# A change to a kernel

A Trainium2 kernel in raw Bass. Each change is traced through the code before it is run; then its result is given, and at the end why.

## The inputs

From the reference program:

~~~python
D_MODEL = 2048
BATCH = 1
SEQ = 256
DEPTH = 1
N_META = 16
BLOCK = 128
PAD = BLOCK - N_META
MIX_W = D_MODEL
GROUP_W = MIX_W // 4
SSM_W = GROUP_W
SSM_H = 16
SSM_G = SSM_W // SSM_H
SSM_P = 64
ML_HEADS = 4
ML_DH = GROUP_W // ML_HEADS
ML_CONV = 4
FX_HEADS = 4
FX_DH = GROUP_W // FX_HEADS
POOL_WINDOWS = (2, 4, 8, 16)
POOL_GW = GROUP_W // len(POOL_WINDOWS)
D_FF = 4 * D_MODEL
EPS = 1e-6
NEG = -1e30
IN_SPLIT = (SSM_W, GROUP_W, GROUP_W, GROUP_W, GROUP_W, ML_HEADS, ML_HEADS, GROUP_W, GROUP_W, GROUP_W, FX_HEADS, GROUP_W)
IN_COLS = sum(IN_SPLIT)
F32 = jnp.float32
_first_inputs = first_inputs
_narrow_inputs = first_inputs
DEPTH_2 = 2
MLA_HEADS = 8
MLA_NOPE_DIM = 128
MLA_ROPE_DIM = 64
MLA_V_DIM = 128
Q_LORA_RANK = 512
KV_LORA_RANK = 256
MLA_WIDTH = MLA_HEADS * MLA_V_DIM
RET_HEADS = 8
RET_QK_DIM = 128
RET_V_DIM = 128
RET_WIDTH = RET_HEADS * RET_V_DIM
RET_CHUNK = 128
MIX_WIDTH = MLA_WIDTH + RET_WIDTH
D_FF_2 = 4 * D_MODEL
Q_BLOCK = 128
def setup_inputs(seed=0):
    out = dict(first_inputs(seed))
    for name, value in second_inputs(seed + 1).items():
        if name != "x":
            out[name + "_2"] = value
    return out
def setup_inputs(seed=0):
    import zlib
    import numpy as np
    out = dict(_drawn_inputs(seed))
    spreads = {}
    factors = {'attn_norm_2': 8.0,
     'q_norm_2': 8.0,
     'kv_norm_2': 8.0,
     'w_uq_2': 4.157,
     'beta_attn_2': 64.0,
     'beta_ret_2': 8.0,
     'mlp_norm_2': 8.0,
     'final_norm_2': 7.726}
    for name, (base, spread) in spreads.items():
        noise = np.random.default_rng([zlib.crc32(name.encode()), seed]).standard_normal(out[name].shape)
        drawn = base * np.exp(spread * noise) if base else spread * noise
        out[name] = __import__('jax').numpy.asarray(drawn.astype(out[name].dtype))
    for name, factor in factors.items():
        out[name] = (out[name] * factor).astype(out[name].dtype)
    return out
~~~

## The kernel

This version passes the check below. Parts that the changes do not touch are left out, as marked.

~~~python
import math
from contextlib import ExitStack
import numpy as np
import concourse.bass as bass
from concourse import mybir
F32 = mybir.dt.float32
F32R = mybir.dt.float32r
I32 = mybir.dt.int32
ALU = mybir.AluOpType
ACT = mybir.ActivationFunctionType
AX = mybir.AxisListType
P = 128
D = 2048
KD = D // P
CHUNKS = D // 512
SEQ = 256
RT = SEQ // P
# ... lines 18 to 28 left out
DH = 128
TAPS = 4
SSM_G, SSM_H, SSM_P = 32, 16, 64
ST = SSM_G * SSM_P // P
# ... lines 33 to 45 left out
V_PRE_MIX, V_PRE_FFN, V_LAM_RE, V_LAM_IM, V_LOG_DT, V_D, V_GLU_B, V_CONV, V_ML_G, V_POOL = (
# ... lines 47 to 49 left out
V_ALL = V_LAYER + DEPTH2 * V_PER_LAYER
# ... lines 51 to 53 left out
def constants():
# ... lines 55 to 63 left out
    parts = dict(
        ident=np.eye(P),
# ... lines 66 to 73 left out
    at, place = 0, {}
    for name, a in parts.items():
        place[name] = (at, a.shape[1])
        at += a.shape[1]
    return np.concatenate(list(parts.values()), 1).astype(np.float32), place
# ... lines 79 to 85 stand in the diff
    heads=dict(tT=16, evT=16, sc=16, wr=8, dS=16, nb=8, pr=8, xp=8, pt=8, vv=16, oo=8, gn=8, evR=8, oq=8, mls=5),
    mixed=dict(grc=1, gsq=1, slu=1, ret=1, msum=1, mx=1, mla=1, tr=8, trhi=8, xt=8),
    add_o=dict(resid=CHUNKS), down=dict(quad=16, sth=128, stl=128, done=RT * CHUNKS - 2), add_ffn=dict(resid=CHUNKS))
# ... lines 89 to 97 left out
def mix_bank(r, n):
    return 4 * (n // 2) + 2 * r + n % 2
LAYER = ("pre_attn", "attn", "lora_norm", "rope", "heads", "mixed", "add_o", "pre_ffn", "up", "down", "add_ffn")
def column_groups():
    out, panel, done, ev = {}, 0, 0, 0
# ... lines 103 to 114 left out
def panel_width(p):
    g = GROUP[PANEL_OF[p][0]]
    return g["ks"] * sum(g["widths"])
# ... lines 118 to 127 left out
FIRST_BANKS, LAST_BANKS = range(0, 4), range(4, 8)
# ... lines 129 to 133 left out
    def stage(self, name):
        at = {}
        for k, steps in STAGES[name].items():
            n = self.n[k]
            at[k] = n
            self.n[k] = n + steps
        if "done" in at:
            at["chunks"], at["end"] = STAGES[name]["done"] + 1, 4 * self.n["quad"]
        return at
    def peek(self, name):
        n = dict(self.n)
        at = self.stage(name)
# ... lines 146 to 152 left out
def build(nc, A, out, place, n_const):
    with ExitStack() as ctx:
# ... lines 155 to 164 left out
        stage = sb("stage", [P, 4, 2 * SEQ], F32R)
        under_stage = nc.alloc_sbuf_tensor_at("under_stage", [P, 4 * 2 * SEQ], F32, offset=stage_at)
        x = sb("x", [P, RT, D])
        big = sb("big", [P, 16384])
# ... lines 169 to 172 left out
        cols = sb("cols", [P, V_ALL])
        def layer_cols(layer):
            return cols[:, V_LAYER + layer * V_PER_LAYER:V_LAYER + (layer + 1) * V_PER_LAYER]
        ss = sb("ss", [P, 24])
        ss_parts = ss[:, 16:24]
        rs = sb("rs", [P, 16])
        R_ATTN, R_Q, R_KV, R_MLA, R_FFN, R_POST = 0, 2, 4, 6, 8, 10
# ... lines 180 to 183 left out
        ident = const("ident")
        eps = const("eps")
        select = const("select").rearrange("p (h n) -> p h n", h=HEADS1)
        def carve(mem, at, *shape):
            n = int(np.prod(shape))
            v = mem[:, at:at + n]
            if len(shape) == 2:
                return v.rearrange("p (a b) -> p a b", a=shape[0])
            if len(shape) == 3:
                return v.rearrange("p (a b c) -> p a b c", a=shape[0], b=shape[1])
            return v
        hT = carve(big, 0, FF // P, SEQ)
        pT = carve(big, 0, 36, L)
        WORK = 36 * L
# ... lines 198 to 202 left out
        zb = carve(big, WORK + 1024, 2, ST, 32)
# ... lines 204 to 227 left out
        fine_c, fine_s = [carve(under_stage, ST * FINE * i, ST, FINE) for i in range(2)]
        coarse_c, coarse_s = [carve(under_stage, 2 * ST * FINE + ST * COARSE * i, ST, COARSE) for i in range(2)]
# ... lines 230 to 236 stand in the diff
        gain = small[:, :]
        proj = carve(big, 0, RT, W_IN2)
        qn = carve(big, RT * W_IN2, RT, HEADS2, DN + DR)
# ... lines 240 to 262 left out
        names = ["raw0", "raw1", "raw2", "raw3", "rawg0", "rawg1", "rawg2", "rawg3",
                 "ar", "bct", "bt", "bu", "bur", "cols", "cpy", "ct", "cv1", "cv2", "dS", "em", "evA",
                 "evD", "evT", "fe", "fin", "fl", "fmix", "fn", "fp", "fsc", "ft", "fv", "fx", "g1", "g2",
                 "g3", "g4", "g5", "gel", "gn", "gsh", "gst", "hi", "hn", "ld_cst", "ld_dt", "dtr", "ld_gain", "ld_gb",
                 "ld_pos", "ld_pw", "ld_rows", "ld_ssm", "ld_x", "ld_xm", "ld_xr", "lo", "mix", "mlx", "msc", "g3f", "fxs", "fxl", "pxs", "pxl", "sxs", "sxl", "mxs", "mxl",
# ... lines 268 to 274 stand in the diff
            return ps[0:rows, bank, at:at + n]
        def chunk_done(at, i):
            return (sig["pan"], at["end"]) if i == at["chunks"] - 1 else (sig["done"], at["done"] + i + 1)
        @block.sync
        def _(sp):
# ... lines 280 to 293 left out
            def square(w, rows0, c0):
                return w[rows0:rows0 + 512, c0].rearrange("(k p) n -> p k n", p=P)
# ... lines 296 to 359 left out
            def up(w1):
                Q = st.stage("up")["quad"]
                with sp.Fori(0, STAGES["up"]["quad"]) as g:
                    quad(Q + g, lambda u: square(w1, 512 * u, bass.ds(g * 512, 512)), tiled(4, 512))
# ... lines 364 to 404 left out
            for ready, count, r, c0, c1 in leaves:
                sp.wait_ge(sig[ready], count)
                sp.dma_start(out[0, r * P:(r + 1) * P, c0:c1], mo[:, r, c0:c1]).then_inc(sig["st_out"], 16)
            sp.wait_ge(sig["st_out"], 16 * (len(leaves) + 1))
        @block.tensor
        def _(pe):
            st = Steps()
            mm, tr = pe.matmul, pe.transpose
            def panel_rows(s, chunks, x_of, start, stop, at=0, bank_of=lambda r, n: 4 * r + n, free=None, done=False):
# ... lines 414 to 418 left out
                for r, n, part, w in order:
                    c0, width = chunks[n]
                    first = part == 0 and w is whi
# ... lines 422 to 425 left out
                    if done and part == 1 and (r, n) != (RT - 1, len(chunks) - 1):
                        last.then_inc(sig["done"], 1)
                return last
            def xT_of(k):
# ... lines 430 to 456 stand in the diff
                def group(Q, g4, bank, wait_tiles, first=False, between=None):
# ... lines 458 to 470 stand in the diff
                            for kk in range(4):
                                k = 4 * u + kk
                                c = kk * 512 + j * P
                                last = mm(psum(bank + j, SEQ), wlo[:, u % 2, c:c + P], xT[:, k, 0:SEQ],
                                          start=False, stop=k == KD - 1)
                            if u == 3 and j < 3:
                                last.then_inc(sig["tile"], 1)
# ... lines 478 to 483 stand in the diff
                    group(Q + 2 * i, at["upd"] + 8 * i, even, True)
                    group(Q + 2 * i + 1, at["upd"] + 8 * i + 4, odd, True)
                return at
            def down1(up_at):
                at = st.stage("down1")
                Q = at["quad"]
                chunks = [(n * 512, 512) for n in range(4)]
                def left(r, n):
                    pe.wait_ge(sig["upd"], up_at["upd"] + 57 + 4 * r + n)
                def four(Q, k4, start, stop):
                    for u in range(4):
                        need_panel(Q, u)
                        pe.wait_ge(sig["stl"], k4 + u + 1)
                        panel_rows(u % 2, chunks, lambda part, r: stage[:, u, part * SEQ + r * P:part * SEQ + (r + 1) * P],
                                   start and u == 0, stop and u == 3, free=left if start and u == 0 else None,
                                   done=stop and u == 3).then_inc(sig["pan"], 1)
                four(Q, at["stl"], True, False)
                with pe.Fori(1, 15) as i:
                    four(Q + i, at["stl"] + 4 * i, False, False)
                four(Q + 15, at["stl"] + 60, False, True)
# ... lines 504 to 506 left out
            tr(psum(0, P), colrow[0], ident).then_inc(sig["cpy"], 1)
            norm_at = st.stage("first_norm")
# ... lines 509 to 523 left out
            def project(q, after={}, first=False):
                for u in range(4):
# ... lines 526 to 535 left out
                    def low(j):
                        if j == 0:
                            need_panel(Q + q, u)
                        for kk in range(8):
                            k, c = 8 * half + kk, kk * 256 + j * P
                            last = mm(psum(j, L), wlo[:, u % 2, c:c + P], xT1[:, k, 0, :], start=False, stop=k == KD - 1)
                        if half and j == 0:
                            last.then_inc(sig["tile"], 1)
                        elif j:
                            last.then_inc(sig["pan"], 1)
# ... lines 546 to 748 left out
            def mix_panel(n, i, between=None):
# ... lines 750 to 753 left out
                for r in range(RT):
# ... lines 755 to 758 left out
                    for n2 in range(2):
# ... lines 760 to 768 left out
                        if i == 15 and (r, n2) != (1, 1):
                            last.then_inc(sig["done"], 1)
                last.then_inc(sig["pan"], 1)
            between = {3: lambda: ml_scores(1), 7: lambda: ml_scores(3), 8: lambda: ml_out(3)}
            then = {0: lambda: ml_scores(0), 2: lambda: ml_out(0), 4: lambda: ml_out(1), 5: lambda: ml_scores(2),
                    6: lambda: ml_out(2), 9: ml_in}
            pool_mix()
            for n, (kind, i) in enumerate(MIX_PANELS):
                need_panel(Q, n)
                if kind == "mix":
                    mix_panel(n, i, between.get(n))
                else:
                    glu_panel(n, i)
# ... lines 782 to 799 stand in the diff
                def panel(half, Q, u, k0, begin=False, end=False):
                    bank = first_bank if half == 0 else 4 - first_bank
# ... lines 802 to 808 left out
                    if end:
                        pe.wait_ge(sig["stl"], k0 + 2 * u + 2)
                        need_panel(Q, u)
                        for n in range(2):
                            for r in range(RT):
# ... lines 814 to 816 left out
                                if (n, r) != (1, RT - 1):
                                    last.then_inc(sig["done"], 1)
# ... lines 819 to 848 left out
            for layer in range(DEPTH2):
                st.enter()
# ... lines 851 to 857 stand in the diff
                P0 = 4 * at["quad"]
                lora, rope, heads, mixed = st.stage("lora_norm"), st.stage("rope"), st.stage("heads"), st.stage("mixed")
                add_o = st.stage("add_o")
                ffn = st.stage("pre_ffn")
# ... lines 862 to 864 left out
                def head_transposes(i):
# ... lines 866 to 874 left out
                    if 1 <= i < 8:
                        pe.wait_ge(sig["evR"], heads["evR"] + i)
# ... lines 877 to 893 left out
                def head_scores(i):
# ... lines 895 to 899 left out
                    t, bank = qkT, Y + 1
# ... lines 901 to 917 left out
                def head_values(i):
# ... lines 919 to 929 left out
                    if 1 <= i <= 8:
                        pe.wait_ge(sig["oq"], heads["oq"] + i)
# ... lines 932 to 939 left out
                def mix_turned(b):
                    if b == 0:
                        pe.wait_ge(sig["mla"], mixed["mla"] + 1)
                        pe.wait_ge(sig["pt"], heads["pt"] + 8)
                    elif b < 4:
                        pe.wait_ge(sig["xt"], mixed["xt"] + b)
# ... lines 946 to 949 left out
                def latents():
                    for r in range(RT):
                        evicted("lat", r, 1)
                    for n in range(3):
                        turn_tiles(lambda k, r: proj[:, r, k * P:(k + 1) * P], n, X + n)
                def between(p, pos):
                    q = 3 * (p - HEAD_PANEL) + pos
                    if (p, pos) == (0, 2) and layer:
# ... lines 958 to 963 stand in the diff
                        if q == mla_turn(i):
                            head_transposes(i)
# ... lines 966 to 983 left out
                    if (p, pos) == RET_MIX_TURN:
                        pe.wait_ge(sig["ret"], mixed["ret"] + 1)
# ... lines 986 to 994 left out
                def product(name, bank, x_of, free, ready=None):
# ... lines 996 to 1040 left out
                def of_xT(k, part, r):
                    return xT[:, k, part * SEQ + r * P:part * SEQ + (r + 1) * P]
                def of_stage(k, part, r):
                    return stage[:, k, part * SEQ + r * P:part * SEQ + (r + 1) * P]
                def of_ckv(k, part, r):
# ... lines 1046 to 1052 stand in the diff
                product("uq1", Y, of_stage, lambda r, n: evicted("rq", 0, r))
                product("kv0", X, of_ckv, after("uq0"))
# ... lines 1055 to 1063 left out
                def heads_left(r, n):
                    if (r, n) == (0, 0):
                        pe.wait_ge(sig["evT"], heads["evT"] + 16)
                        pe.wait_ge(sig["dS"], heads["dS"] + 16)
                        pe.wait_ge(sig["xt"], mixed["xt"] + 4)
                        pe.wait_ge(sig["oo"], heads["oo"] + 8)
                product("o0", Y, of_xT, heads_left, lambda i: pe.wait_ge(sig["xt"], mixed["xt"] + i + 1))
                product("o1", X, of_xT, lambda r, n: pe.wait_ge(sig["xt"], mixed["xt"] + 8))
                def last_tiles():
                    pe.wait_ge(sig["resid"], add_o["resid"] + CHUNKS)
# ... lines 1074 to 1077 left out
                def next_rows(u):
                    if u in (1, 2):
                        if u == 1:
                            pe.wait_ge(sig["resid"], add_ffn["resid"] + 2)
# ... lines 1082 to 1087 left out
        def _(act):
# ... lines 1089 to 1101 left out
            def first_panel(name, width=D):
                split(st.peek(name)["quad"], 0, width)
            def norm_hi(at, gains, banks=range(KD // 2), bank_of=lambda b: b):
                for b in banks:
                    act.wait_ge(sig["tr"], at["tr"] + b + 1)
                    for j in range(2):
# ... lines 1108 to 1114 stand in the diff
                       accum_out=ss[:, col + r:col + r + 1])
                def scales():
# ... lines 1117 to 1124 stand in the diff
                odd = 4 - even
                at = st.stage("up")
                Q, t0, u0 = at["quad"], at["tile"], at["upd"]
                def tiles(g, bank, first=False):
                    for j in range(4):
                        if j < 3:
                            act.wait_ge(sig["tile"], t0 + 3 * g + j + 1)
                        else:
                            act.wait_ge(sig["pan"], 4 * Q + 4 * g + 4)
                        if j >= 2 or not first:
                            act.wait_ge(sig["upd"], u0 + 4 * g + j - 1)
                        act.copy(up_lo[:, j % 2, :], psum(bank + j, SEQ, at=SEQ)).then_inc(sig["uph"], 1)
                quad(Q, D, then, begun=1)
                quad(Q + 1, D, {1: lambda: tiles(0, even, first=True), **extra})
                with act.Fori(1, 8) as i:
                    quad(Q + 2 * i, D, {1: lambda: tiles(2 * i - 1, odd)})
                    quad(Q + 2 * i + 1, D, {1: lambda: tiles(2 * i, even)})
                return lambda: tiles(15, odd)
            def down1(last_tiles):
                at = st.stage("down1")
                def four(i, between=None):
                    for u in range(4):
                        split(at["quad"] + i, u, D)
                        act.copy(stage[:, u, 0:SEQ], hT[:, bass.ds(i * 4 + u, 1), :].rearrange("p o n -> p (o n)"))\
                            .then_inc(sig["sth"], 1)
                        if u == 0 and between:
                            between()
                four(0, last_tiles)
                with act.Fori(1, STAGES["down1"]["quad"]) as i:
                    four(i)
                return at
            def square_chunks(r, chunks, bank_of, scale, done=None):
# ... lines 1157 to 1169 stand in the diff
            first = st.stage("first_norm")
            act.wait_ge(sig["ld_cst"], 16)
            root_table()
            parts = [("ld_x", x[:, 0, :], 0), ("ld_xm", xm, 2), ("ld_x1", x[:, 1, :], 1)]
# ... lines 1174 to 1181 left out
            last.then_inc(sig["ss"], 1)
            fn(rs[:, 12:13], eps, ACT.Exp)
            act.wait_ge(sig["rsr"], first["rsr"] + 1)
            fn(xm, xm, ACT.Copy, scale=rs[0:META, 2:3]).then_inc(sig["xmn"], 1)
            def rows_hi(k0, k1):
                act.wait_ge(sig["cols"], 1)
                for k in range(k0, k1):
                    act.wait_ge(sig["tr"], first["tr"] + k + 1)
# ... lines 1190 to 1361 left out
            fn(hst, hst, ACT.Sqrt, scale=1.0 / DH, bias=eps).then_inc(sig["msq"], 1)
# ... lines 1363 to 1365 left out
            for n in range(12, 20):
                panel(n)
                if n == 14:
                    root_table()
                    act.wait_ge(sig["pan"], 4 * Q + 13)
                    for r in range(RT):
# ... lines 1372 to 1378 stand in the diff
                act.wait_ge(sig["rot"], 1)
# ... lines 1380 to 1386 stand in the diff
            split(st.peek("attn")["quad"], 1, panel_width(1))
            def down(last_tiles, halfway=None):
# ... lines 1389 to 1409 left out
            for layer in range(DEPTH2):
# ... lines 1411 to 1413 left out
                Y = 4 - X
                pre, at = st.stage("pre_attn"), st.stage("attn")
# ... lines 1416 to 1419 left out
                def square(r, at_big, col):
                    fn(big[:, at_big + r * D:at_big + (r + 1) * D], x[:, r, :], ACT.Square,
                       accum_out=ss[:, col + r:col + r + 1])
# ... lines 1423 to 1435 left out
                def latent_squares():
# ... lines 1437 to 1439 left out
                    for r in range(RT):
                        fn(spare[:, 512 * r:512 * r + 512], proj[:, r, C_Q:C_KV], ACT.Square,
                           accum_out=ss[:, R_Q + r:R_Q + r + 1])
# ... lines 1443 to 1478 left out
                def mla_squares(g):
                    h0, h1 = SQUARED[g]
                    act.wait_ge(sig["oq"], heads["oq"] + h1)
                    for r in range(RT):
                        junk = up_lo[:, r, 0:(h1 - h0) * P].rearrange("p (h n) -> p h n", h=h1 - h0)
# ... lines 1484 to 1489 left out
                def ret_root():
                    act.wait_ge(sig["grc"], mixed["grc"] + 1)
                    fn(gstat[:, 2, :], meanvar[:, :, 1], ACT.Sqrt, bias=eps).then_inc(sig["gsq"], 1)
                def gates():
# ... lines 1494 to 1497 left out
                    last.then_inc(sig["slu"], 1)
                def slot(q):
# ... lines 1500 to 1515 left out
                    for b in range(4):
                        if q == mix_turn(b):
# ... lines 1518 to 1526 stand in the diff
                    if p + 1 == LAYER_PANELS:
                        first_panel("up")
                    elif p + 1 >= begun:
# ... lines 1530 to 1538 stand in the diff
                        latent_squares()
                    if p == 9:
# ... lines 1541 to 1547 left out
                    for pos in range(3):
# ... lines 1549 to 1552 left out
                        if pos == 1 and end:
                            if name == "lat":
                                act.wait_ge(sig["rsr"], pre["rsr"] + 1)
# ... lines 1556 to 1559 left out
                            if name == "uq0":
                                act.wait_ge(sig["rsr"], lora["rsr"] + 1)
# ... lines 1562 to 1593 left out
            def squares(r, part, c0, c1):
                return fn(big[:, 4096 + r * D + c0:4096 + r * D + c1], x[:, r, c0:c1], ACT.Square,
                          accum_out=ss_parts[:, 4 * r + part:4 * r + part + 1])
# ... lines 1597 to 1615 left out
        def _(dve):
            st = Steps()
            tt, ts, stt, copy = dve.tensor_tensor, dve.tensor_scalar, dve.scalar_tensor_tensor, dve.tensor_copy
            MUL, ADD, SUB = ALU.mult, ALU.add, ALU.subtract
# ... lines 1620 to 1628 left out
            def first_panel(name, width=D):
                split(st.peek(name)["quad"], 0, width)
            def norm_lo(at, gains, banks=range(KD // 2), bank_of=lambda b: b):
                for b in banks:
                    dve.wait_ge(sig["trhi"], at["trhi"] + b + 1)
                    for j in range(2):
                        k = 2 * b + j
                        last = stt(xT[:, k, SEQ:2 * SEQ], psum(bank_of(b), SEQ, at=SEQ * j), gains[:, k:k + 1],
                                   xT[:, k, 0:SEQ].bitcast(F32), MUL, SUB)
                    last.then_inc(sig["xt"], 1)
            def norm_scales(at, col, power, extra=None):
                dve.wait_ge(sig["ss"], at["ss"] + 1)
                pair = rs[:, col:col + RT]
                last = dve.reciprocal(pair, pair)
                if power == 2:
                    dve.drain()
                    last = tt(pair, pair, pair, MUL)
                last.then_inc(sig["rsr"], 1)
                if extra:
# ... lines 1648 to 1655 stand in the diff
                Q, h0 = at["quad"], at["uph"]
                def tiles(g, bank):
                    for j in range(4):
                        dve.wait_ge(sig["uph"], h0 + 4 * g + j + 1)
                        tt(up_lo[:, j % 2, :], psum(bank + j, SEQ), up_lo[:, j % 2, :], ADD)
                        dve.drain()
                        stt(hT[:, bass.ds(4 * g + j, 1), :].rearrange("p o n -> p (o n)"), up_lo[:, j % 2, :], 0.0,
                            up_lo[:, j % 2, :], ALU.max, MUL).then_inc(sig["upd"], 1)
                quad(Q, D, then, begun=1)
                quad(Q + 1, D, {1: lambda: tiles(0, even), **extra})
                with dve.Fori(1, 8) as i:
                    quad(Q + 2 * i, D, {1: lambda: tiles(2 * i - 1, odd)})
                    quad(Q + 2 * i + 1, D, {1: lambda: tiles(2 * i, even)})
                return lambda: tiles(15, odd)
            def down1(last_tiles):
                at = st.stage("down1")
                def four(i, between=None):
                    for u in range(4):
                        split(at["quad"] + i, u, D)
                        dve.wait_ge(sig["sth"], at["sth"] + 4 * i + u + 1)
                        tt(stage[:, u, SEQ:2 * SEQ], hT[:, bass.ds(i * 4 + u, 1), :].rearrange("p o n -> p (o n)"),
                           stage[:, u, 0:SEQ].bitcast(F32), SUB).then_inc(sig["stl"], 1)
                        if u == 0 and between:
                            between()
                four(0, last_tiles)
# ... lines 1681 to 1690 stand in the diff
                    return slice(n * 512, (n + 1) * 512)
                def scales(r):
                    s = rs[:, R_POST + r:R_POST + r + 1]
                    dve.wait_ge(sig["ss"], at["ss"] + r + 1)
                    dve.reciprocal(s, s)
                    dve.drain()
                    if scale:
# ... lines 1698 to 1722 stand in the diff
            first = st.stage("first_norm")
            dve.wait_ge(sig["ss"], first["ss"] + 1)
            dve.reciprocal(rs[:, 0:RT], rs[:, 0:RT])
            dve.reciprocal(rs[0:META, 2:3], rs[0:META, 2:3]).then_inc(sig["rsr"], 1)
            dve.drain()
            for c in (slice(0, D // 2), slice(D // 2, D)):
# ... lines 1729 to 1731 left out
                if c.start == 0:
                    dve.wait_ge(sig["cpy"], 1)
                    copy(cols[:, 0:P], psum(0, P)).then_inc(sig["cols"], 1)
            def rows_lo(k0, k1):
                for k in range(k0, k1):
                    dve.wait_ge(sig["trhi"], first["trhi"] + k + 1)
                    stt(xT1[:, k, 1, :], psum(4 + k % 4, L), cols[:, V_PRE_MIX + k:V_PRE_MIX + k + 1],
                        xT1[:, k, 0, :].bitcast(F32), MUL, SUB).then_inc(sig["xt"], 1)
# ... lines 1740 to 1981 left out
            def low(k0, source, high, done):
                dve.wait_ge(sig[high], 1)
                tt(xT[:, k0:k0 + 4, SEQ:2 * SEQ], source, xT[:, k0:k0 + 4, 0:SEQ].bitcast(F32), SUB).then_inc(sig[done], 1)
# ... lines 1985 to 2020 left out
            square = carve(big, WORK, 8, DH)
# ... lines 2022 to 2024 left out
            dve.tensor_reduce(hst, square, AX.X, ADD).then_inc(sig["mst"], 1)
# ... lines 2026 to 2032 left out
            for h in range(HEADS1):
                last = stt(pT[:, T_MO + h, tok], psum(6 + h // 2, SEQ, at=SEQ * (h % 2)), cols[:, V_ML_G + h:V_ML_G + h + 1],
                           pT[:, T_MO + h, tok], MUL, MUL)
# ... lines 2036 to 2043 stand in the diff
                dve.drain()
                for r in range(RT):
# ... lines 2046 to 2050 left out
            def rope_cosines():
                dve.wait_ge(sig["rota"], 1)
# ... lines 2053 to 2065 stand in the diff
                        i = n * RT + r
                        if i < 3:
                            dve.wait_ge(sig["done"], first + i + 1)
# ... lines 2069 to 2075 left out
                        if r:
                            last.then_inc(sig["resid"], 1)
                        elif final:
                            last.then_inc(sig["xf"], 1)
# ... lines 2080 to 2107 left out
            for layer in range(DEPTH2):
# ... lines 2109 to 2111 left out
                Y = 4 - X
                pre, at = st.stage("pre_attn"), st.stage("attn")
# ... lines 2114 to 2117 left out
                def low(p):
                    dve.wait_ge(sig["hi"], P0 + p + 1)
                    w = panel_width(p)
                    tt(wlo[:, p % 2, 0:w], raw[:, p % 4, 0:w], whi[:, p % 2, 0:w].bitcast(F32), SUB).then_inc(sig["lo"], 1)
# ... lines 2122 to 2214 left out
                def mla_scaled():
# ... lines 2216 to 2220 left out
                    last.then_inc(sig["mla"], 1)
                def slot(q):
# ... lines 2223 to 2242 left out
                    for b in range(4):
                        if q == mix_turn(b):
# ... lines 2245 to 2252 stand in the diff
                    end = i == GROUP[name]["n"] - 1
                    for pos in range(3):
# ... lines 2255 to 2258 left out
                        if pos == 0:
                            if p == RET_MIX_TURN[0] + 1:
                                norm_lo(mixed, lcol[:, V_BETA:V_BETA + KD], (4,), lambda b: X + b - 4)
                            if p + 1 == LAYER_PANELS:
                                first_panel("up")
                            elif p + 1 >= begun:
# ... lines 2265 to 2271 stand in the diff
                            if p == 10:
                                latents_lo()
# ... lines 2274 to 2327 left out
        def _(pool):
            st = Steps()
            tt, ts = pool.tensor_tensor, pool.tensor_scalar
            MUL, ADD, SUB = ALU.mult, ALU.add, ALU.subtract
            with nc.allow_non_contiguous_dma(reason="vectors and small blocks"):
# ... lines 2333 to 2403 left out
                pool.wait_ge(sig["prm_c"], 1)
                powers()
                pool.wait_ge(sig["tr"], STAGES["first_norm"]["tr"])
# ... lines 2407 to 2424 left out
                def gains(src):
                    pool.dma_start(gain, src.rearrange("o n -> (o n)").partition_broadcast(P)).then_inc(sig["ld_gain"], 16)
                pool.wait_ge(sig["yps"], ST // 2)
# ... lines 2428 to 2451 stand in the diff
                    tt(t2, x2, sin, MUL)
                    pool.drain()
# ... lines 2454 to 2529 left out
~~~

## The check

Each version is built for the chip and then run in the instruction-level simulator with its race detector on. The run must end, and the outputs must be finite and agree with the reference within bounds. A version can fail by a data race, a semaphore race, a deadlock, NaN or inf, wrong values, a read of memory that it has not written, or a refusal by the build. The simulator fills memory that was never written with NaN and refuses most reads of bytes that still belong to an earlier tile.

## Change 1, to the kernel above

~~~diff
--- before.py
+++ after.py
@@ -79,7 +79,7 @@
 NORM = dict(ss=1, rsr=1, tr=8, trhi=8, xt=8)
 STAGES = dict(
     first_norm=dict(ss=1, rsr=1, xn=2, tr=KD, trhi=KD, xt=KD), w_in1=dict(quad=10, tile=18, evA=36),
-    w_out=dict(quad=5, done=3), post=dict(sq=RT, ssum=RT, ss=RT, mo0=CHUNKS, mo1=2, resid0=CHUNKS, resid=CHUNKS),
+    w_out=dict(quad=5, done=3), post=dict(sq=RT * CHUNKS, ssum=RT, ss=RT, resid=CHUNKS),
     pre_ffn=NORM, up=dict(quad=16, tile=48, uph=64, upd=64), down1=dict(quad=16, sth=64, stl=64, done=RT * CHUNKS - 1),
     pre_attn=NORM, attn=dict(quad=16, done=31, evA=17, evD=17),
     lora_norm=dict(ss=1, rsr=1, tr=3, trhi=3, xt=3), rope=dict(rope=2),
@@ -230,7 +230,7 @@
         dbl = [carve(under_stage, 2 * ST * (FINE + COARSE) + ST * FINE // 2 * i, ST, FINE // 2) for i in range(4)]
         soft_f = carve(under_stage, 2 * ST * (FINE + COARSE), 2, L)
         mo = carve(big, 0, RT, D)
-        junk = big[:, 4096:6144]
+        junk = carve(big, 4096, RT, D)
         xm = big[0:META, 6144:8192]
         colrow = [carve(big, 8192, P), carve(big, WORK + 16 * L + 15 * ST, P)]
         dt_rows = big[V_LOG_DT:V_LOG_DT + ST, 8448:8450]
@@ -268,7 +268,7 @@
                  "msq", "mst", "mtr", "mx", "nb", "nh", "nv", "oo", "pan", "pl", "pm", "pr", "prm_a", "prm_b",
                  "pt", "pw", "resid", "rope", "rot", "rota", "sc", "sg", "sm", "ss", "st_out", "sth", "stl",
                  "tT", "tr", "trhi", "upd", "uph", "vev", "vtr", "vv", "wm", "wr", "xn", "xp",
-                 "xt", "gsq", "grc", "ret", "msum", "mla", "done", "rsr", "tile", "sq", "ssum", "yps", "yst", "yt", "prm_c", "s5rot", "yev", "ld_x1", "ld_cst2", "evG", "ld_rows2", "zeros", "cpy2", "rawh0", "rawh1", "rawh2", "rawh3", "xmn", "mo0", "mo1", "resid0", "zb", "zs", "xf", "fin0", "fin1", "evR", "oq", "mls", "slu"]
+                 "xt", "gsq", "grc", "ret", "msum", "mla", "done", "rsr", "tile", "sq", "ssum", "yps", "yst", "yt", "prm_c", "s5rot", "yev", "ld_x1", "ld_cst2", "evG", "ld_rows2", "zeros", "cpy2", "rawh0", "rawh1", "rawh2", "rawh3", "xmn", "zb", "zs", "xf", "fin0", "fin1", "evR", "oq", "mls", "slu"]
         sig = {n: ctx.enter_context(nc.semaphore(n)) for n in names}
         block = ctx.enter_context(nc.Block())
         def psum(bank, n=512, rows=P, at=0):
@@ -430,27 +430,32 @@
                 return lambda part, r: xT[:, k, part * SEQ + r * P:part * SEQ + (r + 1) * P]
             def need_panel(Q, u):
                 pe.wait_ge(sig["lo"], 4 * Q + u + 1)
-            def tile_banks(at, tile, ready):
-                for b in range(KD // 2):
-                    ready(b)
-                    for j in range(2):
-                        for r in range(RT):
-                            last = tr(psum(b, P, at=SEQ * j + P * r), tile(2 * b + j, r), ident)
-                    last.then_inc(sig["tr"], 1)
+            def turn_tiles(tile, b, bank):
+                for j in range(2):
+                    for r in range(RT):
+                        last = tr(psum(bank, P, at=SEQ * j + P * r), tile(2 * b + j, r), ident)
+                last.then_inc(sig["tr"], 1)
+            def x_tile(k, r):
+                return x[:, r, k * P:(k + 1) * P]
             def keep_busy(n):
                 for _ in range(n):
                     mm(psum(0, P), ident, ident, start=True, stop=True)
-            def norm(name, resid, mo0=None):
+            def turn_chunk(at, sums, n):
+                pe.wait_ge(sig["resid"], sums["resid"] + n + 1)
+                if n >= 2:
+                    pe.wait_ge(sig["xt"], at["xt"] + 2 * n - 2)
+                for b in (2 * n, 2 * n + 1):
+                    turn_tiles(x_tile, b, 4 + b % 4)
+            def norm(name, sums):
                 at = st.stage(name)
-                if mo0 is not None:
-                    pe.wait_ge(sig["mo0"], mo0 + 1)
-                    keep_busy(12)
-                tile_banks(at, lambda k, r: x[:, r, k * P:(k + 1) * P],
-                           lambda b: pe.wait_ge(sig["resid"], resid["resid"] + b // 2 + 1))
+                pe.wait_ge(sig["ssum"], sums["ssum"] + 1)
+                keep_busy(10)
+                for n in range(2):
+                    turn_chunk(at, sums, n)
                 return at
             def tiles_left(at):
                 return lambda r, n: pe.wait_ge(sig["xt"], at["xt"] + 4 * r + n + 1)
-            def up(norm_at, even=0, between=None):
+            def up(norm_at, even=0, between=None, chunk=None):
                 odd = 4 - even
                 at = st.stage("up")
                 Q = at["quad"]
@@ -458,13 +463,15 @@
                     for u in range(4):
                         pe.wait_ge(sig["hi"], 4 * Q + u + 1)
                         for j in range(4):
-                            if first:
+                            if first and not chunk:
                                 pe.wait_ge(sig["xt"], norm_at["xt"] + max(2 * u + 2, j + 1))
                             if u == 0 and wait_tiles:
                                 pe.wait_ge(sig["upd"], g4 + j - 7)
                             for kk in range(4):
                                 k = 4 * u + kk
                                 c = kk * 512 + j * P
+                                if first and chunk and j == 0 and kk % 2 == 0:
+                                    pe.wait_ge(sig["xt"], norm_at["xt"] + k // 2 + 1)
                                 mm(psum(bank + j), whi[:, u % 2, c:c + P], xT[:, k, :], start=k == 0, stop=False)
                         need_panel(Q, u)
                         for j in range(4):
@@ -478,6 +485,8 @@
                         last.then_inc(sig["pan"], 1)
                         if u == 0 and between:
                             between()
+                        if first and chunk and u < 2:
+                            chunk(u + 2)
                 group(Q, at["upd"], even, False, first=True, between=between)
                 group(Q + 1, at["upd"] + 4, odd, False)
                 with pe.Fori(1, 8) as i:
@@ -782,18 +791,11 @@
                 if n in then:
                     then[n]()
             sums = st.stage("post")
-            at = norm("pre_ffn", sums, sums["mo0"])
-            down1(up(at))
+            at = norm("pre_ffn", sums)
+            down1(up(at, chunk=lambda n: turn_chunk(at, sums, n)))
             sums = st.stage("post")
             steps = st.per_layer["resid"] - STAGES["add_o"]["resid"]
             assert steps == STAGES["post"]["resid"]
-            def turn_tiles(tile, b, bank):
-                for j in range(2):
-                    for r in range(RT):
-                        last = tr(psum(bank, P, at=SEQ * j + P * r), tile(2 * b + j, r), ident)
-                last.then_inc(sig["tr"], 1)
-            def x_tile(k, r):
-                return x[:, r, k * P:(k + 1) * P]
             def down(up_at, first_bank, halfway=None):
                 at = st.stage("down")
                 Q = at["quad"]
@@ -851,7 +853,7 @@
                 X = 4 * layer
                 Y = 4 - X
                 if layer == 0:
-                    pre = norm("pre_attn", dict(resid=sums["resid"]), sums["mo0"])
+                    pre = norm("pre_attn", sums)
                 else:
                     pre = st.stage("pre_attn")
                 at = st.stage("attn")
@@ -958,6 +960,8 @@
                         pe.wait_ge(sig["resid"], add_o["resid"])
                         for b in range(4, 8):
                             turn_tiles(x_tile, b, Y + b - 4)
+                    if p in (1, 2) and pos == 2 and not layer:
+                        turn_chunk(pre, sums, p + 1)
                     if (p, pos) == LATENT_TURN:
                         latents()
                     for i in range(8):
@@ -1046,7 +1050,7 @@
                     return ckv[:, k, part * SEQ + r * P:part * SEQ + (r + 1) * P]
                 def after(name):
                     return lambda r, n: evicted(name, r, n)
-                product("lat", X, of_xT, lambda r, n: pe.wait_ge(sig["xt"], pre["xt"] + 2 * r + n + 1),
+                product("lat", X, of_xT, lambda r, n: pe.wait_ge(sig["xt"], pre["xt"] + (2 * r + n + 1 if layer else 1)),
                         lambda i: pe.wait_ge(sig["xt"], pre["xt"] + i + 1))
                 product("rq", Y, of_xT, lambda r, n: pe.wait_ge(sig["xt"], pre["xt"] + KD // 2))
                 product("uq0", X, of_stage, lambda r, n: pe.wait_ge(sig["xt"], lora["xt"] + 3))
@@ -1108,7 +1112,7 @@
                         k = 2 * b + j
                         last = fn(xT[:, k, 0:SEQ], psum(bank_of(b), SEQ, at=SEQ * j), ACT.Copy, scale=gains[:, k:k + 1])
                     last.then_inc(sig["trhi"], 1)
-            def norm(name, gains, at_big, col):
+            def norm(name, gains, at_big, col, bank_of=lambda b: 4 + b % 4):
                 at = st.stage(name)
                 def square(r):
                     fn(big[:, at_big + r * D:at_big + (r + 1) * D], x[:, r, :], ACT.Square,
@@ -1117,8 +1121,8 @@
                     square(1)
                     act.drain()
                     fn(rs[:, col:col + RT], ss[:, col:col + RT], ACT.Sqrt, scale=1.0 / D, bias=eps).then_inc(sig["ss"], 1)
-                return at, square, {1: lambda: norm_hi(at, gains, banks=FIRST_BANKS),
-                            2: lambda: (norm_hi(at, gains, banks=LAST_BANKS), square(0)), 3: scales}
+                return at, {1: lambda: norm_hi(at, gains, FIRST_BANKS, bank_of), 2: lambda: norm_hi(at, gains, (4, 5), bank_of),
+                            3: lambda: (norm_hi(at, gains, (6, 7), bank_of), square(0)), 4: scales}
             def root_table():
                 fn(rs[:, 12:13], eps, ACT.Sqrt)
             def up(then, extra={}, even=0):
@@ -1157,13 +1161,11 @@
                 for i, n in enumerate(chunks):
                     if done is not None:
                         act.wait_ge(*chunk_done(done, len(chunks) * r + i))
-                    last = fn(mo[:, r, n * 512:(n + 1) * 512], psum(bank_of(r, n)), ACT.Square, scale=scale,
-                              accum_out=ss_parts[:, 4 * r + n:4 * r + n + 1])
-                return last
+                    fn(junk[:, r, n * 512:(n + 1) * 512], psum(bank_of(r, n)), ACT.Square, scale=scale,
+                       accum_out=ss_parts[:, 4 * r + n:4 * r + n + 1]).then_inc(sig["sq"], 1)
             def post(at, scale, bank_of=lambda r, n: 4 * r + n, chunks=range(CHUNKS)):
                 for r in range(RT):
-                    last = square_chunks(r, chunks, bank_of, scale(r), at)
-                    last.then_inc(sig["sq"], 1)
+                    square_chunks(r, chunks, bank_of, scale(r), at)
                     act.wait_ge(sig["ssum"], at["ssum"] + r + 1)
                     fn(rs[:, R_POST + r:R_POST + r + 1], ss[:, R_POST + r:R_POST + r + 1], ACT.Sqrt, scale=1.0 / D,
                        bias=eps).then_inc(sig["ss"], 1)
@@ -1372,7 +1374,7 @@
                         square_chunks(r, (0, 1), mix_bank, 1.0)
             at = w_out
             sums = {**at, **st.stage("post")}
-            pre, _, then = norm("pre_ffn", cols[:, V_PRE_FFN:V_PRE_FFN + KD], 12288, R_FFN)
+            pre, then = norm("pre_ffn", cols[:, V_PRE_FFN:V_PRE_FFN + KD], 12288, R_FFN)
             first_panel("up")
             post(sums, lambda r: 1.0, mix_bank, (2, 3))
             def rope_sines():
@@ -1380,7 +1382,7 @@
                 fn(rsin[:, :, :], rsin[:, :, :], ACT.Sin)
                 fn(rcos[:, :, :], rcos[:, :, :], ACT.Sin).then_inc(sig["rota"], 1)
                 root_table()
-            at = down1(up(then, {3: rope_sines}))
+            at = down1(up(then, {4: rope_sines}))
             first_panel("attn", panel_width(0))
             act.wait_ge(sig["rsr"], pre["rsr"] + 1)
             post({**at, **st.stage("post")}, lambda r: rs[:, R_FFN + r:R_FFN + r + 1])
@@ -1518,9 +1520,10 @@
                             norm_hi(mixed, lcol[:, V_BETA:V_BETA + KD], (b,), lambda b: Y + 2)
                 gains = lcol[:, V_ATTN:V_ATTN + KD]
                 begun = 1 if layer else 2
+                late = 0 if layer else 1
                 if layer == 0:
                     act.wait_ge(sig["cols"], 2)
-                    norm_hi(pre, gains)
+                    norm_hi(pre, gains, FIRST_BANKS, lambda b: 4 + b)
                 for p in range(LAYER_PANELS):
                     name, i = PANEL_OF[p]
                     end = i == GROUP[name]["n"] - 1
@@ -1530,9 +1533,11 @@
                         high(p + 1)
                     if p == 1 and layer:
                         norm_hi(pre, gains, LAST_BANKS, lambda b: Y + b - 4)
-                    if p == 2:
+                    if p in (2, 3) and not layer:
+                        norm_hi(pre, gains, (2 * p, 2 * p + 1), lambda b: b)
+                    if p == 2 + late:
                         square(0, 8192, R_ATTN)
-                    if p == 3:
+                    if p == 3 + late:
                         square(1, 8192, R_ATTN)
                         root(R_ATTN)
                     if p == 8:
@@ -1648,8 +1653,9 @@
                     extra()
             def norm(name, gains, col, power, extra=None):
                 at = st.stage(name)
-                return {1: lambda: norm_lo(at, gains, banks=FIRST_BANKS), 2: lambda: norm_lo(at, gains, banks=LAST_BANKS),
-                        4: lambda: norm_scales(at, col, power, extra)}
+                bank_of = lambda b: 4 + b % 4
+                return {0: lambda banks: norm_lo(at, gains, banks, bank_of), 2: lambda: norm_lo(at, gains, (4, 5), bank_of),
+                        3: lambda: norm_lo(at, gains, (6, 7), bank_of), 4: lambda: norm_scales(at, col, power, extra)}
             def up(then, extra={}, even=0):
                 odd = 4 - even
                 at = st.stage("up")
@@ -1681,10 +1687,10 @@
                 with dve.Fori(1, STAGES["down1"]["quad"]) as i:
                     four(i)
                 return at
-            def post(gains_loaded, scale=None, bank_of=lambda r, n: 4 * r + n):
+            def post(early, scale=None, bank_of=lambda r, n: 4 * r + n):
                 at = st.stage("post")
                 def total(r):
-                    dve.wait_ge(sig["sq"], at["sq"] + r + 1)
+                    dve.wait_ge(sig["sq"], at["sq"] + (6 + 2 * r if early else 4 + 4 * r))
                     dve.tensor_reduce(ss[:, R_POST + r:R_POST + r + 1], ss_parts[:, 4 * r:4 * r + 4], AX.X, ADD)\
                         .then_inc(sig["ssum"], 1)
                 def chunk(n):
@@ -1698,25 +1704,16 @@
                         tt(s, s, scale(r), MUL)
                         dve.drain()
                     return s
-                def normed(r, n, s):
-                    return stt(mo[:, r, chunk(n)], psum(bank_of(r, n)), s, gain[:, chunk(n)], MUL, MUL)
-                total(0)
-                dve.wait_ge(sig["ld_gain"], 16 * gains_loaded)
-                s0 = scales(0)
-                for n in range(CHUNKS):
-                    normed(0, n, s0).then_inc(sig["mo0"], 1)
-                    if n == 2:
-                        total(1)
-                s1 = scales(1)
-                dve.wait_ge(sig["ld_xr"], 16)
-                for n in range(CHUNKS):
-                    last = normed(1, n, s1)
-                    if n < 2:
-                        dve.drain()
-                        dve.wait_ge(sig["resid0"], at["resid0"] + n + 1)
-                        tt(x[:, 1, chunk(n)], x[:, 1, chunk(n)], mo[:, 1, chunk(n)], ADD).then_inc(sig["resid"], 1)
-                    else:
-                        last.then_inc(sig["mo1"], 1)
+                def gained(r, n):
+                    squared = (4 * (n // 2) + 2 * r + n % 2) if early else 4 * r + n
+                    dve.wait_ge(sig["sq"], at["sq"] + squared + 1)
+                    tt(mo[:, r, chunk(n)], psum(bank_of(r, n)), gain[:, chunk(n)], MUL)
+                def added(r, n):
+                    s = rs[:, R_POST + r:R_POST + r + 1]
+                    last = stt(x[:, r, chunk(n)], mo[:, r, chunk(n)], s, x[:, r, chunk(n)], MUL, ADD)
+                    if r:
+                        last.then_inc(sig["resid"], 1)
+                return gained, total, scales, added
             dve.wait_ge(sig["ld_dt"], 16)
             copy(colrow[0][V_LOG_DT:V_LOG_DT + ST, :].rearrange("j (g p) -> j g p", g=2),
                  dt_rows.unsqueeze(2).to_broadcast([ST, 2, SSM_P])).then_inc(sig["dtr"], 1)
@@ -2036,8 +2033,13 @@
             last.then_inc(sig["mlx"], 1)
             panel(11)
             low(4, pT[:, T_MO:T_MO + 4, tok], "mxs", "mxl")
+            gained, total, scales, added = post(True, bank_of=mix_bank)
             for n in range(12, 20):
                 panel(n)
+                if n in (15, 16):
+                    dve.wait_ge(sig["ld_gain"], 16)
+                    for r in range(RT):
+                        gained(r, n - 15)
             def rope_angles():
                 dve.wait_ge(sig["ld_pos"], 16 * RT)
                 copy(pos_f[:, :], pos_i[:, :])
@@ -2053,13 +2055,45 @@
                 tt(rcos[:, :, :], rcos[:, :, :], rcos[:, :, :], MUL)
                 dve.drain()
                 ts(rcos[:, :, :], rcos[:, :, :], -2.0, 1.0, MUL, ADD)
+            gained(0, 2)
+            gained(0, 3)
+            total(0)
+            scales(0)
+            gained(1, 2)
+            dve.wait_ge(sig["ld_xr"], 16)
+            added(0, 0)
+            added(0, 1)
+            total(1)
+            gained(1, 3)
+            scales(1)
+            added(1, 0)
+            added(1, 1)
+            added(0, 2)
+            added(1, 2)
+            then = norm("pre_ffn", cols[:, V_PRE_FFN:V_PRE_FFN + KD], R_FFN, 2, rope_angles)
+            then[0]((0, 1))
             first_panel("up")
-            post(1, bank_of=mix_bank)
-            then = norm("pre_ffn", cols[:, V_PRE_FFN:V_PRE_FFN + KD], R_FFN, 2, rope_angles)
+            then[0]((2, 3))
+            added(0, 3)
+            added(1, 3)
             down1(up(then, {4: rope_cosines}))
             ffn_scale = lambda r: rs[:, R_FFN + r:R_FFN + r + 1]
-            first_panel("attn", panel_width(0))
-            post(2, ffn_scale)
+            gained, total, scales, added = post(False, ffn_scale)
+            dve.wait_ge(sig["ld_gain"], 32)
+            for n in range(CHUNKS):
+                gained(0, n)
+            total(0)
+            gained(1, 0)
+            scales(0)
+            gained(1, 1)
+            gained(1, 2)
+            total(1)
+            gained(1, 3)
+            scales(1)
+            added(0, 0)
+            added(1, 0)
+            added(0, 1)
+            added(1, 1)
             def add_half(at, first, half, bank, last_pan, scale=None, final=False):
                 for n in range(2):
                     for r in range(RT):
@@ -2245,8 +2279,14 @@
                             norm_lo(mixed, lcol[:, V_BETA:V_BETA + KD], (b,), lambda b: Y + 2)
                 gains = lcol[:, V_ATTN:V_ATTN + KD]
                 begun = 1 if layer else 2
+                late = 0 if layer else 1
                 if layer == 0:
-                    norm_lo(pre, gains)
+                    norm_lo(pre, gains, (0,), lambda b: 4 + b)
+                    first_panel("attn", panel_width(0))
+                    norm_lo(pre, gains, (1, 2, 3), lambda b: 4 + b)
+                    for n in (2, 3):
+                        for r in range(RT):
+                            added(r, n)
                     dve.wait_ge(sig["lo"], P0 + 2)
                 for p in range(LAYER_PANELS):
                     name, i = PANEL_OF[p]
@@ -2265,7 +2305,9 @@
                                 low(p + 1)
                             if p == 1 and layer:
                                 norm_lo(pre, gains, LAST_BANKS, lambda b: Y + b - 4)
-                            if p == 4:
+                            if p in (2, 3) and not layer:
+                                norm_lo(pre, gains, (2 * p, 2 * p + 1), lambda b: b)
+                            if p == 4 + late:
                                 norm_scales(pre, R_ATTN, 1)
                             if p == 9:
                                 latent_scales()
@@ -2428,24 +2470,10 @@
                 gains(A["g_post_mix"])
                 pool.wait_ge(sig["mxl"], 1)
                 pool.dma_start(x[:, :, :], A["x"][0].rearrange("(r p) n -> p r n", p=P)).then_inc(sig["ld_xr"], 16)
-                def post_adds(at):
-                    for n in range(CHUNKS):
-                        pool.wait_ge(sig["mo0"], at["mo0"] + n + 1)
-                        c = slice(n * 512, (n + 1) * 512)
-                        tt(x[:, 0, c], x[:, 0, c], mo[:, 0, c], ADD).then_inc(sig["resid0"], 1)
-                    for n in range(2, CHUNKS):
-                        pool.wait_ge(sig["mo1"], at["mo1"] + n - 1)
-                        c = slice(n * 512, (n + 1) * 512)
-                        tt(x[:, 1, c], x[:, 1, c], mo[:, 1, c], ADD).then_inc(sig["resid"], 1)
-                at = st.stage("post")
-                st.stage("pre_ffn")
-                st.stage("up")
-                pool.wait_ge(sig["ld_xr"], 16)
-                post_adds(at)
+                for name in ("post", "pre_ffn", "up", "down1", "post"):
+                    st.stage(name)
                 pool.wait_ge(sig["resid"], CHUNKS)
                 gains(A["g_post_ffn"])
-                st.stage("down1")
-                post_adds(st.stage("post"))
                 def rotate(head, half, cos, sin, t1, t2):
                     x1, x2 = head[..., 0:half], head[..., half:2 * half]
                     tt(t1, x1, sin, MUL)
~~~

### Trace

1. Hunks in order.
- `STAGES["post"]`: `sq` 2 to 8; `mo0`, `mo1`, `resid0` go.
- `junk`: [P,2048] becomes [P,2,2048], big 4096..8192.
- Semaphore names: three removed.
- PE: `turn_tiles` moves up; `turn_chunk` on banks 4..7; `norm` waits `ssum` and turns two chunks; `up` gets `chunk`; `between` turns chunks 2, 3 in layer 0; the `lat` free wait drops to `xt`+1.
- ACT: `norm` split over keys 1..4; squares go to `junk`, one `sq` each; `rope_sines` at key 4; `late` shift.
- DVE: `post` split into `gained`, `total`, `scales`, `added`; `first_panel` calls move.
- Pool: `post_adds` removed.

2. `sq` counts, first post. ACT issues r=0 (0,1), r=1 (0,1), then in `post` r=0 (2,3), r=1 (2,3). The index `4*(n//2)+2*r+n%2` gives (0,0)=0, (1,1)=3, (0,2)=4, (1,3)=7, the same order. `total(0)` waits 6, `total(1)` waits 8. In the second post the order is 4r+n and the totals wait 4 and 8. All eight increments come from ACT, so each count names one event.

3. Can ACT and DVE block each other in the first post? ACT squares (0,2), (0,3), then waits `ssum`+1. DVE's `gained(0,3)` needs `sq` 6, then `total(0)` gives `ssum` 1; `scales(0)` waits `ss` 1; `gained(1,2)` needs `sq` 7, which ACT reaches after its root. No cycle. In the second post `gained(1,0)` needs `sq` 5 after `total(0)`; ACT gets there. No cycle.

4. Does `added` read `mo` or `s` too early on the same engine? The Trainium skill's Vector page says the pipeline flush does not make a same-engine read-after-write safe. `scales(r)` contains `dve.drain()` after the reciprocal, and again after the scale multiply. Every `gained(0,n)` used by `added(0,0)` precedes the drain of `scales(0)`; `gained(1,3)` precedes `scales(1)`, which precedes `added(1,0)`. In the second post all `gained` precede `scales(1)`. Closed by the drains. `tt` takes one PSUM and one SBUF input, and `stt` takes two SBUF inputs at partition 0; both are legal.

5. Early `gained` and squares write `big`, where `pT` lies (36*272 = 9792 columns). ACT's squares write 4096..5120 and 6144..7168 after `pan` 4Q+13. That count is the completion of the first output half, whose K=16 tiles include those guarded by `mxl`, the last printed reader of `pT`. DVE's `gained` follows by `sq`. The remaining readers of those tiles sit in left-out lines. In the second post `hT` covers all of `big`, but the first `done` comes in the last `four`, u=3, after `pe.wait_ge(sig["stl"], ...)` for the last tile, so every `hT` read is over.

6. `keep_busy(10)` writes bank 0 after `ssum`+1. `total(0)` follows `gained(0,0)` on DVE and itself waited for ACT's square of bank 0. Both readers are past.

7. `turn_chunk` banks: n=0 on 4,5; n=1 on 6,7; n=2 on 4,5 after `xt`+2; n=3 on 6,7 after `xt`+4. Under `mix_bank` banks 4..7 hold (0,2), (0,3), (1,2), (1,3). `resid`+1 comes from `added(1,0)`, after all eight `gained` in both posts. For n=2, `xt`+2 means DVE finished b=0,1, the last readers of 4,5. No bank collision.

8. `up` on PE, u=0: waits `xt` 1 and 2 at kk 0 and 2 with j=0; low parts need `lo` 1; then chunk 2 needs `resid` 3. DVE before `up`: `added(1,2)` (resid 3), `then[0]((0,1))`, `first_panel`, `then[0]((2,3))`, `added(1,3)` (resid 4). ACT key 1 needs `tr` 4, which PE gave in `norm` from `resid` 2. u=1 waits `xt` 3,4, then chunk 3; u=2 waits 5,6; u=3 waits 7,8. The next group on banks 4..7 follows `xt` 8 on PE. No cycle.

9. Do key 4 on ACT and key 0 on DVE reach the right code? ACT's `quad` is left out; DVE's already served key 4. Key 0 holds a one-argument lambda, and that dictionary goes to `quad(Q, D, then, begun=1)`, which begins at panel 1. The bodies are not printed.

10. `pre_attn`, layer 0. PE turns chunk 2 at p=1, chunk 3 at p=2; panel 4 waits `xt`+5. ACT handles b=4,5 at p=2, b=6,7 at p=3, banks 4..7 as `4 + b % 4` wrote them. `square(0,...)` at p=3 follows `norm_hi(6,7)`, so all of x is final. `root` at p=4, `norm_scales` at p=5. `rq` on Y=4 waits `xt`+8, so banks 4..7 are free by then. `lat` on banks 0..3 with `xt`+1 follows all `gained`. Evictions into `proj` come after `lat`, hence after the last `added`.

11. Does moving `first_panel("attn", ...)` behind the second post disturb `lo`? Earlier DVE gave `lo` P0+1 before its `total` calls. Now it comes after `norm_lo(pre, gains, (0,), ...)`. `dve.wait_ge(sig["lo"], P0 + 2)` with `begun = 2` shows another engine gives panel 1's increment. ACT's split of panel 1 depends on `ssum`+2, which no longer implies panel 0's `lo`, and Pool's removed `post_adds` also no longer implies it. If that producer has no wait on `lo` P0+1, PE's `lo` wait for panel 0 could be met by panel 1: a semaphore race. The producer's lines are left out, so this stays open.

12. `junk` changed shape. The only printed top-level use is `junk[:, r, ...]`, which fits; `mla_squares` binds its own. Whether the first norm's left-out lines use it is not shown. `xm` at 6144..8192 is an early buffer, before the squares.

13. Pool: stages `post`, `pre_ffn`, `up`, `down1`, `post` are all still advanced. `resid` 4 comes from `added(1,3)`, after the last read of `gain` in the first post, so the reload is safe; DVE waits `ld_gain` 32 before reusing it. `resid` stays 4 per post, so the `steps` assertion holds. No printed line still waits on the removed semaphores.

14. Weighing: every printed chain closes. The riskiest printed access is the late turning into banks 4..7, closed by `pe.wait_ge(sig["xt"], at["xt"] + 2 * n - 2)`. The main remaining doubt is the order of the two `lo` increments in step 11, which would show as a semaphore race; a lesser one is a build error over `junk`. The forecast is a pass, with moderate confidence.

Verdict before the run: it passes the check (chance of passing: 57 in 100).

### Result

The version deadlocked.

~~~text
DeadlockException: Deadlock detected!
simulate(): machine quiescent with 33 timeline(s) still parked — deadlock:
  core 0 I-12344: parked on SemWait { wait: SyncWait { sync_type: semaphore, id: 177, ant_name: Some("pan"), wait_mode: sem_ge_imm, wait_value: Some(189), wait_reg: None }, receive_overhead_ns: 8 }
  core 0 I-15269: parked on SemWait { wait: SyncWait { sync_type: semaphore, id: 142, ant_name: Some("hi"), wait_mode: sem_ge_imm, wait_value: Some(253), wait_reg: None }, receive_overhead_ns: 7 }
  core 0 I-17680: parked on SemWait { wait: SyncWait { sync_type: semaphore, id: 156, ant_name: Some("lo"), wait_mode: sem_ge_imm, wait_value: Some(189), wait_reg: None }, receive_overhead_ns: 8 }
[cut]
~~~

## Trying a fix

The message, cut after three waits, shows `hi` 253, `lo` 189 and `pan` 189. The quads before `attn` are 10 + 5 + 16 + 16 = 47, so its first panel is 4 * 47 + 1 = 189. The change moved DVE's `first_panel("attn", panel_width(0))` behind `st.stage("attn")`. Its `st.peek("attn")` then starts 16 quads later, at 63, and DVE waits for `hi` 4 * 63 + 1 = 253. ACT cannot get there: PE needs `lo` 189 from DVE before it can raise `pan` to 189. Which engine owns the `lo` and `pan` waits is not shown; likely Pool and ACT. The repair must split quad 47 at the new place. The staged `at["quad"]` holds it and keeps the later placement. ACT's call stays before its stage, so it needs no change.

~~~diff
--- before.py
+++ after.py
@@ -2283,5 +2283,5 @@
                 if layer == 0:
                     norm_lo(pre, gains, (0,), lambda b: 4 + b)
-                    first_panel("attn", panel_width(0))
+                    split(at["quad"], 0, panel_width(0))
                     norm_lo(pre, gains, (1, 2, 3), lambda b: 4 + b)
                     for n in (2, 3):
~~~

DVE now waits for `hi` 189, which ACT raises before the second post, and delivers `lo` 189, so PE can raise `pan` to 189. The `sq` chain has already passed PE's last `down1` panel, so `wlo` is free. The remaining risk is the order of the increments to `lo` 189 and 190, whose second producer is left out; the parked `lo` wait suggests it waits for the first. The late chunk turns in layer 0 run here for the first time, but their printed waits close. Chance of passing: 77 in 100.

The patched version passed the check.

The passed run confirms that the wrong quad held the kernel up, and that the late chunk turns and both posts complete. The patched version was not run on a chip. The patch cures the fault and gives up nothing: the split stays behind `norm_lo(pre, gains, (0,), ...)`. That DVE's `split` waits on `hi` at four times its quad plus one was a guess at left-out lines, which the message fits. No printed line shows another place to mend.

## Why change 1 failed

`peek` copies the running counters, so a call to `first_panel` finds its stage's first panel only while that stage has not been entered. `stage` enters it by `self.n[k] = n + steps`. Before the change, the DVE's call stood ahead of the layer loop and was protected by that place alone. On a chip (not run) these waits are just as unsatisfiable by the code's own counts. The hang page of the Trainium skill lists such waits as a cause of hangs.

The trace in hindsight. Step 11 stopped at the right line but asked only about order. It assumed that the moved `first_panel("attn", ...)` still served panel 0 of `attn`, without evaluating `st.peek(name)["quad"]` at the new place.

Step 14's "every printed chain closes" is therefore false. So is step 10's reliance on `lat` running, since TensorE never gets panel 0's `lo`.

Step 11's own suspicion, another engine's `lo` increment for panel 1 racing with this one, was not reported. The patched version issues its increment at the same place and passed the simulator, so the run gives that suspicion no support. The worry over `junk` in step 12 did not come about either.

To carry over. When a call that reads a running counter, such as `st.peek`, is moved, recompute its value at the new place. Here a move past `st.stage("attn")` shifted a wait by 16 quads, 64 semaphore counts.
